# A change to a kernel

A Trainium2 kernel in raw Bass. Each change is traced through the code before it is run; then its result is given, and at the end why.

## The inputs

From the reference program:

~~~python
D_MODEL = 1024
BATCH = 1
SEQ = 2048
DEPTH = 2
CHUNK = 64
N_A_LAYERS = DEPTH // 2
N_B_LAYERS = DEPTH - N_A_LAYERS
RET_HEADS = 4
RET_QK_DIM = D_MODEL // RET_HEADS
RET_V_DIM = 2 * RET_QK_DIM
RET_WIDTH = RET_HEADS * RET_V_DIM
SWA_HEADS = 16
SWA_KV_HEADS = 2
SWA_GROUP = SWA_HEADS // SWA_KV_HEADS
SWA_HEAD_DIM = 64
SWA_WIDTH = SWA_HEADS * SWA_HEAD_DIM
WINDOW = 128
WINDOW_CHUNKS = WINDOW // CHUNK
ROPE_THETA = 10000.0
EPS = 1e-6
NEG_INF = -1e30
kernel_name = "yoco_retention_swa_sink_hybrid"
_drawn_inputs = setup_inputs
def setup_inputs(seed: int = 0) -> dict:
    key = jax.random.key(seed)
    ks = jax.random.split(key, 12)
    f32 = jnp.float32
    x = jax.random.normal(ks[0], (BATCH, SEQ, D_MODEL), f32)
    ret_norm = 1.0 + 0.02 * jax.random.normal(ks[1], (N_A_LAYERS, D_MODEL), f32)
    ret_w_in = jax.random.normal(ks[2], (N_A_LAYERS, D_MODEL, 2 * D_MODEL + 2 * RET_WIDTH), f32) * D_MODEL ** -0.5
    ret_w_out = jax.random.normal(ks[3], (N_A_LAYERS, RET_WIDTH, D_MODEL), f32) * RET_WIDTH ** -0.5
    kv_norm = 1.0 + 0.02 * jax.random.normal(ks[4], (D_MODEL,), f32)
    w_kv = jax.random.normal(ks[5], (D_MODEL, 2 * SWA_KV_HEADS * SWA_HEAD_DIM), f32) * D_MODEL ** -0.5
    swa_norm = 1.0 + 0.02 * jax.random.normal(ks[6], (N_B_LAYERS, D_MODEL), f32)
    swa_w_in = jax.random.normal(ks[7], (N_B_LAYERS, D_MODEL, 2 * SWA_WIDTH), f32) * D_MODEL ** -0.5
    swa_sinks = 2.0 + jax.random.normal(ks[8], (N_B_LAYERS, SWA_HEADS), f32)
    swa_w_out = jax.random.normal(ks[9], (N_B_LAYERS, SWA_WIDTH, D_MODEL), f32) * SWA_WIDTH ** -0.5
    final_norm = 1.0 + 0.02 * jax.random.normal(ks[10], (D_MODEL,), f32)
    return {"x": x, "ret_norm": ret_norm, "ret_w_in": ret_w_in, "ret_w_out": ret_w_out,
            "kv_norm": kv_norm, "w_kv": w_kv, "swa_norm": swa_norm, "swa_w_in": swa_w_in,
            "swa_sinks": swa_sinks, "swa_w_out": swa_w_out, "final_norm": final_norm}
def setup_inputs(seed=0):
    import zlib
    import numpy as np
    out = dict(_drawn_inputs(seed))
    spreads = {}
    factors = {'kv_norm': 8.0, 'swa_norm': 8.0, 'swa_sinks': 8.0, 'final_norm': 2.923}
    for name, (base, spread) in spreads.items():
        noise = np.random.default_rng([zlib.crc32(name.encode()), seed]).standard_normal(out[name].shape)
        drawn = base * np.exp(spread * noise) if base else spread * noise
        out[name] = __import__('jax').numpy.asarray(drawn.astype(out[name].dtype))
    for name, factor in factors.items():
        out[name] = (out[name] * factor).astype(out[name].dtype)
    return out
~~~

## The kernel

This version passes the check below. Parts that the changes do not touch are left out, as marked.

~~~python
from contextlib import ExitStack
import numpy as np
import concourse.bass as bass
from concourse import mybir
F32 = mybir.dt.float32
F32R = mybir.dt.float32r
I32 = mybir.dt.int32
ALU = mybir.AluOpType
ACT = mybir.ActivationFunctionType
AX_X = mybir.AxisListType.X
P = 128
SEQ, D = 2048, 1024
BT = 512
BLOCKS = SEQ // BT
TT = BT // P
KT = D // P
HEADS, DK, DV = 4, 256, 512
RC = 256
SH, SKV, SD = 16, 2, 64
CH = 64
NCH = BT // CH
EPS = 1e-6
X_ORDER = (4, 5, 6, 7, 0, 1, 2, 3)
NEG = -1e30
CHUNK = 2048
HEAD_CHUNKS = 8
POST_CHUNKS = 14
KV, Q0, Q1, O0 = 0, 1, 5, 10
GATE_CHUNK = [3, 3, 4, 4, 7, 7, 8, 9]
HALF_CHUNKS = (8, 9)
STEP_CHUNK = {0: 6, 3: 7, 7: 8, 10: 9, 12: 10, 15: 11}
BLOCK_CHUNKS = HEADS * HEAD_CHUNKS + POST_CHUNKS
class Count:
    def __init__(self, sem, head=0, post=0, unit=1, credit=0):
        self.sem, self.head, self.post = sem, head, post
        self.unit, self.credit = unit, credit
        self.total = HEADS * head + post
class Place:
    def __init__(self, section, b=0, h=None):
        self.section, self.b, self.h = section, b, h
    def __call__(self, c, n):
        if self.section == "start":
            return n * c.unit
        base = c.credit + n
        if self.section == "post":
            base += HEADS * c.head
        assert base > 0
        value = self.b * (c.total * c.unit) + base * c.unit
        if self.section == "head" and c.head:
            value = value + self.h * (c.head * c.unit)
        return value
def build(nc, x, x_t, stream, rope_a, rope_b, mask, ident, ret_cols, gains, sinks, fnorm, out):
    with ExitStack() as ctx:
        def sb(name, shape, dt=F32):
            return ctx.enter_context(nc.sbuf_tensor(name, shape, dt))
        def count(name, **kw):
            return Count(ctx.enter_context(nc.semaphore(name)), **kw)
        ps = ctx.enter_context(nc.psum_tensor("ps", [P, 8, 512], F32))
# ... lines 59 to 62 left out
        split_w = nc.dram_tensor("split_w", [BLOCK_CHUNKS * P, 2, CHUNK], F32, kind="Internal").ap()
# ... lines 64 to 67 left out
        kwin = sb("kwin", [P, SKV, 10, CH])
# ... lines 69 to 77 left out
        nprev = sb("nprev", [P, 1])
# ... lines 79 to 94 left out
        mx = sb("mx", [P, 4])
        mxs = sb("mxs", [P, 4])
        nm = sb("nm", [P, 2, 4])
# ... lines 98 to 116 left out
        on = ff[:, 0:2048].rearrange("p (t e) -> p t e", t=TT)
# ... lines 118 to 120 left out
        qt = ff[:, 0:4096].rearrange("p (i n f c) -> p i n f c", i=2, n=NCH, f=4)
        sgt = ff[:, 4096:8192].rearrange("p (f t) -> p f t", f=KT)
        probs = ff[:, 8192:9216].rearrange("p (a j k) -> p a j k", a=2, j=4)
# ... lines 124 to 222 left out
        qk_masked = count("qk_masked", post=2)
        mx_done = count("row_max", post=16)
# ... lines 225 to 227 left out
        e_done = count("exps", post=16)
# ... lines 229 to 244 left out
        INITS, CONSTS = 6, 4
        passed = ctx.enter_context(nc.semaphore("waits_passed"))
        block = ctx.enter_context(nc.Block())
        def chunk_view(c, kt):
            return [w[c % 2].rearrange("p (k n) -> p k n", k=kt) for w in (whi, wlo)]
        def chunk_gain(n):
            c = n - HEADS * HEAD_CHUNKS
            if c < 0 or c >= O0:
                return None
            if c == KV:
                return 1, 0, KT, CHUNK
            if c in (Q0, Q0 + 1, Q1, Q1 + 1):
                return 2, 4 * ((c - Q0) % 2), 4, CHUNK
            return 2, 0, KT, CHUNK // 2 if c in HALF_CHUNKS else CHUNK
        @block.sync
        def _(sp):
            sp.dma_start(gain[:, :, :], gains).then_inc(gain_loaded.sem, 16)
            def width(n):
                return CHUNK // 2 if n - HEADS * HEAD_CHUNKS in HALF_CHUNKS else CHUNK
            def raw_source(n):
                post = n - HEADS * HEAD_CHUNKS
                row = n - (post > HALF_CHUNKS[0])
                first = CHUNK // 2 if post == HALF_CHUNKS[1] else 0
                return stream[row * P:(row + 1) * P, first:first + width(n)]
            def store_chunk(n):
                sp.wait_ge(w_ready[n % 2].sem, 16 * (n // 2 + 1))
                sp.dma_start(split_w[n * P:(n + 1) * P, :, 0:width(n)],
                             whl[n % 2][:, :, 0:width(n)].bitcast(F32)).then_inc(w_stored[n % 2].sem, 16)
            for n in range(BLOCK_CHUNKS):
# ... lines 274 to 276 left out
                if n == 0:
                    for dst, src in ((idt[:, :], ident), (rcol[:, :], ret_cols), (tri[:, :], mask), (sink[:, :, :], sinks)):
                        sp.dma_start(dst, src).then_inc(consts.sem, 16)
                if n >= 1:
                    store_chunk(n - 1)
            store_chunk(BLOCK_CHUNKS - 1)
            for i in range(2):
                sp.wait_ge(w_stored[i].sem, 16 * (BLOCK_CHUNKS // 2))
            def load_split(at, c, src, width):
                sp.wait_ge(w_used.sem, at(w_used, c - 1))
                sp.dma_start(whl[c % 2][:, :, 0:width].bitcast(F32), src).then_inc(w_ready[c % 2].sem, 16)
            with sp.Fori(1, BLOCKS) as b:
                with sp.Fori(0, HEADS) as h:
# ... lines 290 to 297 left out
        def _(pool):
# ... lines 299 to 302 left out
            pool.memset(ones[:, :], 1.0).then_inc(inits.sem, 1)
            pool.memset(nprev[:, :], NEG).then_inc(inits.sem, 1)
            pool.wait_ge(mhalf_set.sem, 1)
            pool.wait_ge(gain_loaded.sem, 16)
            def x_root(n):
                cols = slice(4, 16) if n else slice(0, 4)
                pool.wait_ge(xms_done.sem, n + 1)
                pool.tensor_tensor(xall[:, cols], xms[:, cols], mhalf[:, cols], ALU.pow).then_inc(xrstd_done.sem, 1)
            def h_root(at, n):
                pool.wait_ge(ms_done.sem, at(ms_done, n))
                pool.tensor_tensor(rstd[:, :], ms[:, :], mhalf[:, 0:4], ALU.pow).then_inc(rstd_done.sem, 1)
# ... lines 314 to 328 left out
            def o_root(at):
                pool.wait_ge(o_var.sem, at(o_var, 1))
                pool.tensor_tensor(ors[:, :], ov2[:, :], mhalf[:, 0:4], ALU.pow).then_inc(o_rstd.sem, 1)
# ... lines 332 to 359 left out
        def _(pe):
            def three(dst, lhs, rhs, start, stop):
                pe.matmul(dst, lhs[0], rhs[0], start=start, stop=False)
                pe.matmul(dst, lhs[0], rhs[1], start=False, stop=False)
                return pe.matmul(dst, lhs[1], rhs[0], start=False, stop=stop)
            def over_tokens(t, bank, c, width, xs, first_kt, kts, start, stop):
                w = chunk_view(c, kts)
                for k in range(kts):
                    tok = slice(t * P, (t + 1) * P)
                    mm = three(ps[:, bank, 0:width], [v[:, first_kt + k, tok] for v in xs],
                               [v[:, k, 0:width] for v in w], start and k == 0, stop and k == kts - 1)
                return mm
            xs = [xhi, xlo]
            def w_wait(at, c):
                pe.wait_ge(w_ready[c % 2].sem, at(w_ready[c % 2], c // 2 + 1))
            def next_rms_row(at, bank):
                pe.wait_ge(xdiag_done.sem, at(xdiag_done, 1))
                for t in range(TT):
                    mm = pe.matmul(ps[:, bank, t * P:(t + 1) * P], rdiag[:, t, :], idt[:, :], start=True, stop=True)
                mm.then_inc(xrow_mm.sem, 1)
            def one_block(b, first, last):
# ... lines 381 to 428 left out
                    def update(c, times=1):
                        for d in range(2):
                            for k in range(2):
                                t = 2 * c + k
                                mm = three(ps[:, 2 * c + d, :], [v[:, t, d * P:(d + 1) * P] for v in kthl],
                                           [v[:, t, :] for v in vhl], k == 0, k == 1)
                            if first and c == 0 and d == 0:
                                mm.then_inc(o_cross.sem, 1)
                        mm.then_inc(u_mm.sem, times)
                    def cross(t):
                        for d in range(2):
                            mm = three(ps[:, 4 + t, :], [v[:, d, t * P:(t + 1) * P] for v in qhl],
                                       [v[:, d, :] for v in rhl], d == 0, False)
                        return mm
                    def inner(t, alone=False):
                        c = t // 2
                        for k in range(t % 2 + 1):
                            mm = three(ps[:, 4 + t, :], [v[:, c, k, (t % 2) * P:(t % 2 + 1) * P] for v in shl],
                                       [v[:, 2 * c + k, :] for v in vhl], alone and k == 0, k == t % 2)
                        mm.then_inc(o_mm.sem, 1)
# ... lines 449 to 465 left out
                    def transpose_y(t):
                        pe.wait_ge(y_done.sem, at(y_done, t + 1))
                        for e in range(4):
                            tr = pe.transpose(ps[:, 4 + t, e * P:(e + 1) * P], on[:, t, e * P:(e + 1) * P], idt[:, :])
                        tr.then_inc(yt_mm.sem, 1)
# ... lines 471 to 493 left out
                if first:
                    one_head(0, True)
                with pe.Fori(1 if first else 0, HEADS) as h:
                    one_head(h)
# ... lines 498 to 507 left out
                for k in range(KT):
                    if k in (0, 4, 5, 6, 7):
                        pe.wait_ge(x_lo.sem, at(x_lo, max(k + 1, 4)))
                    for t in range(TT):
                        mm = three(ps[:, t, 0:256], [v[:, k, t * P:(t + 1) * P] for v in xs],
# ... lines 513 to 515 left out
                def query_tile(i, half, t):
                    mm = over_tokens(t, (4 if i == 0 else 0) + t, Q0 + half, BT, xs, 4 * half, 4, half == 0, half == 1)
                    if half == 1 and t < 3:
                        mm.then_inc(q2_mm.sem, 1)
                    elif t == 3:
                        mm.then_inc(w_used.sem, 1)
                def transpose_q(i, t):
                    pe.wait_ge(q2_rot.sem, at(q2_rot, 2 * (4 * i + t + 1)))
                    for f in range(4):
                        tr = pe.transpose(ps[:, (4 if i == 0 else 0) + t, f * P:(f + 1) * P],
                                          qrot[:, f * P:(f + 1) * P], idt[:, :])
                    tr.then_inc(q2_tr.sem, 1)
# ... lines 528 to 536 left out
                for t in range(TT):
                    mm = pe.matmul(ps[:, 1, t * P:(t + 1) * P], rdiag[:, t, :], idt[:, :], start=True, stop=True)
                mm.then_inc(rrow_mm.sem, 1)
                w_wait(at, Q0 + 2 - 1)
# ... lines 541 to 547 left out
                def gate_half(f, half):
                    c = GATE_CHUNK[f]
                    if half == 0 and GATE_CHUNK[f - 1] != c:
                        w_wait(at, c)
                    width = CHUNK // 2 if c in HALF_CHUNKS else CHUNK
                    w = [v[c % 2][:, 0:width].rearrange("p (k n) -> p k n", k=KT) for v in (whi, wlo)]
                    col = 0 if c in HALF_CHUNKS else (f % 2) * P
                    for k in range(4 * half, 4 * half + 4):
                        mm = three(ps[:, f % 4, :], [v[:, k, col:col + P] for v in w],
                                   [v[:, k, :] for v in xs], k == 0, k == KT - 1)
                    if half == 1:
                        mm.then_inc(g2_mm.sem if f in (0, 2, 4) else w_used.sem, 1)
                for f in range(4):
                    if f == 0:
                        pe.wait_ge(k_win.sem, at(k_win, 4))
                    if f == 1:
                        pe.wait_ge(rrow_done.sem, at(rrow_done, 1))
                    gate_half(f, 0)
                    gate_half(f, 1)
                    if f == 0:
                        transpose_q(0, 3)
                def scores(s):
                    i, n = divmod(s, NCH)
                    if n == 0:
                        pe.wait_ge(q2_out.sem, at(q2_out, 4 * (i + 1)))
                    if s >= 2:
                        pe.wait_ge(e_done.sem, at(e_done, s - 1))
                    step = 6 if n % 2 else 5
                    for r in range(2):
                        mm = pe.matmul(ps[:, 4 + s % 2, r * 256:(r + 1) * 256],
                                       qt[:, i, n, 2 * r:2 * r + 2, :].rearrange("p f c -> p (f c)"),
                                       kwin[:, :, n // 2:n // 2 + step + 1:step, :], start=True, stop=True)
                    mm.then_inc(qk.sem, 1)
                def transpose_p(s):
                    pe.wait_ge(p_done.sem, at(p_done, s + 1))
                    if s >= 1:
                        pe.wait_ge(pt_lo.sem, at(pt_lo, s))
                    for j in range(4):
                        tr = pe.transpose(ps[:, 6, j * P:(j + 1) * P], probs[:, s % 2, j, :], idt[:, :])
                    tr.then_inc(p_tr.sem, 1)
                def values(s):
                    n = s % NCH
                    pe.wait_ge(pt_lo.sem, at(pt_lo, s + 1))
                    if s >= 1:
                        pe.wait_ge(y2.sem, at(y2, 2 * s))
                    if s == 0:
                        pe.wait_ge(v_win.sem, at(v_win, 2))
                    three(ps[:, 7, :], [vwin[:, w, n % 2, n // 2, :] for w in range(2)],
                          [v[:, s % 2, :] for v in pthl], True, True).then_inc(pv.sem, 1)
                def window_out(n, half, t):
                    w = chunk_view(2 * half + n, 4)
                    for k in range(4):
                        mm = three(ps[:, 4 * n + t, :], [v[:, 4 * half + k, t * P:(t + 1) * P] for v in y2hl],
                                   [v[:, k, :] for v in w], half == 0 and k == 0, half == 1 and k == 3)
                    if t == 3:
                        mm.then_inc(w_used.sem, 1)
                    elif half == 1:
                        mm.then_inc(o2_mm.sem, 1)
                def filler(s):
                    if s == 0:
                        w_wait(at, Q1)
                    if s < 2:
                        pe.wait_ge(g2_scaled.sem, at(g2_scaled, 2 * s + 2))
                        query_tile(1, 0, 2 * s)
                        query_tile(1, 0, 2 * s + 1)
                    elif s < 6:
                        if s == 2:
                            w_wait(at, Q1 + 2 - 1)
                        query_tile(1, 1, s - 2)
                    elif s < 14:
                        f, half = divmod(s - 6 + 8, 2)
                        if half == 0:
                            pe.wait_ge(q2_out.sem, at(q2_out, f + 1))
                        gate_half(f, half)
                    else:
                        if s == 14:
                            w_wait(at, O0)
                            pe.wait_ge(y2_lo.sem, at(y2_lo, 4))
                        pe.wait_ge(g2_scaled.sem, at(g2_scaled, s - 14 + 5))
                        window_out(0, 0, s - 14)
                for s in range(16 + 2):
                    if s < 16:
                        scores(s)
                    if 4 <= s < 8:
                        transpose_q(1, s - 4)
                    if s >= 16:
                        filler(s)
                    if s >= 2:
                        values(s - 2)
                    if 1 <= s < 17:
                        transpose_p(s - 1)
                    if s < 16:
                        filler(s)
                w_wait(at, O0 + 2 - 1)
                pe.wait_ge(e_done.sem, at(e_done, 16))
                for t in range(TT):
                    if t == 2:
                        pe.wait_ge(pt_lo.sem, at(pt_lo, 16))
                    if t == 3:
                        pe.wait_ge(y2.sem, at(y2, 32))
                    window_out(1, 0, t)
                pe.wait_ge(y2_lo.sem, at(y2_lo, 8))
                for n in range(2):
                    w_wait(at, O0 + 3 + n - 1)
                    for t in range(TT):
                        window_out(n, 1, t)
                        if n == 0 and t == 3 and not last:
                            pe.wait_ge(h2_add.sem, at(h2_add, 1))
                            next_rms_row(at, 0)
            one_block(0, True, False)
            with pe.Fori(1, BLOCKS - 1) as b:
                one_block(b, False, False)
            one_block(BLOCKS - 1, False, True)
        @block.scalar
        def _(act):
            def square_sums(at, final):
                for t in range(TT):
                    if final:
                        act.wait_ge(h2_add.sem, at(h2_add, 5 + t))
                    act.activation(squares[:, t, :], hres[:, t, :], ACT.Square, accum_out=ssq[:, t:t + 1]).then_inc(sq_sum.sem, 1)
            def load_xt(i, blk):
                act.dma_start(xt[:, 4 * i:4 * i + 4, :],
                              x_t[bass.ds(blk * P, P), i * 4 * BT:(i + 1) * 4 * BT].rearrange("p (k t) -> p k t", k=4)
                              ).then_inc(xt_loaded[i].sem, 16)
            def load_ropes(blk):
                act.dma_start(cosa[:, :, :], rope_a[bass.ds(blk * P, P), :].rearrange("p (a t) -> p a t", a=2)).then_inc(ropes_loaded.sem, 16)
                act.dma_start(cosb[:, :, :], rope_b[bass.ds(blk * P, P), :].rearrange("p (a t) -> p a t", a=2)).then_inc(ropes_loaded.sem, 16)
            def load_x(blk):
                act.dma_start(hres[:, :, :], x[bass.ds(blk * BT, BT), :].rearrange("(t p) d -> p t d", p=P)).then_inc(x_loaded.sem, 16)
            def next_hi(at, half):
                act.wait_ge(xt_loaded[half].sem, at(xt_loaded[half], 1))
                for k in range(4 * half, 4 * half + 4):
                    act.activation(xhi[:, k, :], xt[:, k, :], ACT.Copy, scale=gain[:, 0, k:k + 1]).then_inc(x_hi.sem, 1)
            def load_rows(blk):
                act.dma_start(xtok, x[blk * BT:(blk + 1) * BT, :].rearrange("(t p) d -> p t d", p=P)).then_inc(xtok_loaded.sem, 16)
            def row_squares(blk):
                act.wait_ge(xtok_loaded.sem, 16 * blk)
                for t in range(TT):
                    ins = act.activation(xtok[:, t, :], xtok[:, t, :], ACT.Square, accum_out=xssq[:, 4 * blk + t:4 * blk + t + 1])
                ins.then_inc(xsq_sum.sem, 1)
# ... lines 688 to 700 left out
            def store_out(blk):
                for t in range(TT):
                    act.wait_ge(fin.sem, Place("post", blk)(fin, t + 1))
                    act.dma_start(out[bass.ds(blk * BT + t * P, P), :], hres[:, t, :]).then_inc(out_stored.sem, 16)
            def one_block(b, first, last):
                def one_head(h, seam=False):
                    at = Place("head", b, h)
                    col = lambda n: rcol[:, bass.ds(h * 16 + n, 1)]
                    st = state[:, bass.ds(h * (2 * DV), 2 * DV)]
                    act.wait_ge(o_mm.sem, at(o_mm, 0))
# ... lines 711 to 749 left out
                    def yt_to_hi(t):
                        act.wait_ge(yt_mm.sem, at(yt_mm, t + 1))
                        act.activation(ythl[0][:, :, t * P:(t + 1) * P], ps[:, 4 + t, :].rearrange("p (e c) -> p e c", e=4),
                                       ACT.Copy).then_inc(yt_hi.sem, 1)
                    act.wait_ge(o_bias.sem, at(o_bias, 1))
                    for t in range(TT):
                        act.activation(on[:, t, :], ps[:, 4 + t, :], ACT.Identity, scale=oscale[:, t:t + 1],
                                       bias=obias[:, t:t + 1]).then_inc(o_norm.sem, 1)
                    for t in range(TT):
                        if t < 3:
# ... lines 760 to 769 left out
                else:
                    one_head(0, True)
                    with act.Fori(1, HEADS) as h:
                        one_head(h)
# ... lines 774 to 777 left out
                square_sums(at, False)
                act.activation(kwin[:, :, 5, :], kwin[:, :, 9, :], ACT.Copy).then_inc(k_carry.sem, 1)
                act.wait_ge(k_parts.sem, at(k_parts, 2))
                act.wait_ge(v_carry.sem, at(v_carry, 1))
# ... lines 782 to 784 left out
                act.wait_ge(k_carry.sem, at(k_carry, 1))
                for g in range(SKV):
                    rows = slice(g * SD, (g + 1) * SD)
                    for odd in range(2):
                        act.activation(kwin[rows, g, 6 * odd:6 * odd + 4, :],
                                       ps[rows, 0, :].rearrange("p (t o c) -> p t o c", t=TT, o=2)[:, :, odd, :],
                                       ACT.Copy).then_inc(k_win.sem, 1)
                act.wait_ge(rrow_mm.sem, at(rrow_mm, 1))
                act.activation(rrow, ps[:, 1, :], ACT.Copy).then_inc(rrow_done.sem, 1)
                def store_q(i, t):
                    act.wait_ge(q2_tr.sem, at(q2_tr, 4 * i + t + 1))
                    act.activation(qt[:, i, 2 * t:2 * t + 2, :, :],
                                   ps[:, (4 if i == 0 else 0) + t, :].rearrange("p (f n c) -> p n f c", f=4, n=2),
                                   ACT.Copy, scale=SD ** -0.5).then_inc(q2_out.sem, 1)
                def gate_silu(f):
                    act.wait_ge(g2_scaled.sem, at(g2_scaled, f + 1))
                    act.activation(sgt[:, f, :], sgt[:, f, :], ACT.Silu).then_inc(g2_silu.sem, 1)
                for t in range(TT):
                    store_q(0, t)
                for f in range(4):
                    gate_silu(f)
                def split_y(f):
                    act.activation(y2hl[0][:, f, :], sgt[:, f, :], ACT.Copy).then_inc(y2_hi.sem, 1)
                for s in range(18):
                    if s < 16:
                        act.wait_ge(nm_done.sem, at(nm_done, s + 1))
                        if s >= 2:
                            act.wait_ge(p_tr.sem, at(p_tr, s - 1))
                        for j in range(4):
                            act.activation(probs[:, s % 2, j, :], ps[:, 4 + s % 2, j * P:(j + 1) * P], ACT.Exp, bias=nm[:, s % 2, j:j + 1],
                                           accum_out=esum[:, s % 2, j:j + 1])
                        act.wait_ge(sd_done.sem, at(sd_done, s + 1))
                        act.activation(esk[:, s % 2, :], sd[:, s % 2, :], ACT.Exp).then_inc(e_done.sem, 1)
                    if 4 <= s < 8:
                        store_q(1, s - 4)
                    if s >= 1 and s < 17:
                        act.wait_ge(p_tr.sem, at(p_tr, s))
                        if s >= 3:
                            act.wait_ge(pv.sem, at(pv, s - 2))
                        act.activation(pthl[0][:, (s - 1) % 2, :], ps[:, 6, :], ACT.Copy).then_inc(pt_hi.sem, 1)
                    if s == 16:
                        for f in range(4, 8):
                            gate_silu(f)
                    if s in (10, 11):
                        if s == 10:
                            act.wait_ge(y2.sem, at(y2, 16))
                        split_y(2 * (s - 10))
                        split_y(2 * (s - 10) + 1)
                    if s == 16:
                        if not last:
                            act.wait_ge(qk.sem, at(qk, 16))
                            load_xt(1, b + 1)
                            act.wait_ge(g2_scaled.sem, at(g2_scaled, 8))
                            load_ropes(b + 1)
# ... lines 839 to 843 left out
                if not last:
                    load_xt(0, b + 1)
                    next_hi(at, 1)
                    next_hi(at, 0)
                square_sums(at, True)
                if last:
                    store_out(b)
            one_block(0, True, False)
            with act.Fori(1, BLOCKS - 1) as b:
                one_block(b, False, False)
            one_block(BLOCKS - 1, False, True)
            act.wait_ge(out_stored.sem, 16 * (1 + 4 * BLOCKS))
        @block.vector
        def _(dve):
            def less_hi(dst, src, hi, c):
                return dve.tensor_tensor(dst, src, hi.bitcast(F32), ALU.subtract).then_inc(c.sem, 1)
            def scaled_less_hi(dst, src, scale, hi, c):
                return dve.scalar_tensor_tensor(dst, src, scale, hi.bitcast(F32), ALU.mult, ALU.subtract).then_inc(c.sem, 1)
            def mean_square(at, n, squares):
                dve.wait_ge(sq_sum.sem, at(sq_sum, squares))
                dve.tensor_scalar(ms[:, :], ssq[:, :], 1.0 / D, EPS, ALU.mult, ALU.add).then_inc(ms_done.sem, 1)
            def spread(root, c):
                dve.tensor_tensor(rdiag, ones[:, :].unsqueeze(1).broadcast_to([P, TT, P]),
                                  root[:, :].unsqueeze(2).broadcast_to([P, TT, P]), ALU.mult).then_inc(c.sem, 1)
            def next_root(at, blk):
                dve.tensor_copy(xrstd[:, :], xall[:, bass.ds(blk * 4, 4)]).then_inc(vcol_step.sem, 1)
                dve.wait_ge(vcol_step.sem, at(vcol_step, 1))
                dve.tensor_tensor(vcol[:, :, :], rcol[:, :].rearrange("p (h c) -> p h c", h=HEADS)[:, :, 0:4],
                                  xrstd[:, :].unsqueeze(1).broadcast_to([P, HEADS, 4]), ALU.mult).then_inc(vcol_done.sem, 1)
                spread(xrstd, xdiag_done)
            def scale_ropes(at, bank):
                dve.wait_ge(ropes_loaded.sem, at(ropes_loaded, 2))
                dve.wait_ge(xrow_mm.sem, at(xrow_mm, 1))
                dve.tensor_tensor(cosa[:, :, :], cosa[:, :, :], ps[:, bank:bank + 1, :].broadcast_to([P, 2, BT]),
                                  ALU.mult).then_inc(ropes_scaled.sem, 1)
            def next_lo(at, first, n):
                k = X_ORDER[n]
                dve.wait_ge(x_hi.sem, at(x_hi, first + n + 1))
                scaled_less_hi(xlo[:, k, :], xt[:, k, :], gain[:, 0, k:k + 1], xhi[:, k, :], x_lo)
            def split_chunk(n):
                dve.wait_ge(w_hi.sem, n + 1)
                if chunk_gain(n) is None:
                    ins = dve.tensor_tensor(wlo[n % 2], raw[n % 2][:, :], whi[n % 2].bitcast(F32), ALU.subtract)
                else:
                    norm, first_kt, kts, width = chunk_gain(n)
                    lo, hi, src = [v[:, 0:width].rearrange("p (k n) -> p k n", k=kts) for v in (wlo[n % 2], whi[n % 2], raw[n % 2])]
                    for k in range(kts):
                        ins = dve.scalar_tensor_tensor(lo[:, k, :], src[:, k, :], gain[:, norm, first_kt + k:first_kt + k + 1],
                                                       hi[:, k, :].bitcast(F32), ALU.mult, ALU.subtract)
                ins.then_inc(w_ready[n % 2].sem, 16)
            dve.memset(state[:, :], 0.0).then_inc(inits.sem, 1)
            dve.memset(kwin[:, :, :, :], 0.0).then_inc(inits.sem, 1)
            at = Place("start")
            split_chunk(0)
            for n in range(KT):
                next_lo(at, 0, n)
            dve.wait_ge(xsq_sum.sem, 1)
            dve.tensor_scalar(xms[:, 0:4], xssq[:, 0:4], 1.0 / D, EPS, ALU.mult, ALU.add).then_inc(xms_done.sem, 1)
            split_chunk(1)
            dve.wait_ge(consts.sem, 16 * CONSTS)
# ... lines 904 to 907 left out
            def norm_tile(blk, t, roots):
                dve.wait_ge(rstd_done.sem, Place("post", blk)(rstd_done, roots))
                dve.scalar_tensor_tensor(hres[:, t, :], hres[:, t, :], rstd[:, t:t + 1], fn[:, :],
                                         ALU.mult, ALU.mult).then_inc(fin.sem, 1)
            def final_norm(blk):
                dve.wait_ge(fn_loaded.sem, Place("post", blk)(fn_loaded, 1))
                for t in range(TT):
                    norm_tile(blk, t, 2)
            def one_block(b, first, last):
                def one_head(h, seam=False):
                    at = Place("head", b, h)
                    n0 = h * HEAD_CHUNKS if first else None
                    if first and h > 0:
                        split_chunk(n0 + 1)
                    col = lambda n, m=1: rcol[:, bass.ds(h * 16 + n, m)]
                    st = state[:, bass.ds(h * (2 * DV), 2 * DV)]
                    r_flat = [r.rearrange("p d e -> p (d e)") for r in rhl]
                    def rope(n, dst):
                        both = [P, 2, BT]
                        dve.tensor_tensor(rot, ps[:, 2 * n:2 * n + 2, :], cosa[:, 0:1, :].broadcast_to(both), ALU.mult).then_inc(rope_mul.sem, 1)
                        dve.tensor_tensor(sinp, ps[:, 2 * n:2 * n + 2, :], cosa[:, 1:2, :].broadcast_to(both), ALU.mult).then_inc(rope_mul.sem, 1)
                        dve.wait_ge(rope_mul.sem, at(rope_mul, 2 * n + 2))
                        dve.tensor_tensor(dst[:, 0, :], rot[:, 0, :], sinp[:, 1, :], ALU.subtract).then_inc(rope_rot.sem, 1)
                        dve.tensor_tensor(dst[:, 1, :], rot[:, 1, :], sinp[:, 0, :], ALU.add).then_inc(rope_rot.sem, 1)
                    dve.wait_ge(ropes_scaled.sem, at(ropes_scaled, 0))
                    dve.wait_ge(w_used.sem, at(w_used, 1))
# ... lines 934 to 967 left out
                    def state_update(c, times=1):
                        dve.wait_ge(u_mm.sem, at(u_mm, c + 1))
                        dve.wait_ge(r_lo.sem, at(r_lo, c + 1))
                        dve.scalar_tensor_tensor(st, st, col(12), ps[:, 2 * c:2 * c + 2, :].rearrange("p d e -> p (d e)"),
                                                 ALU.mult, ALU.add).then_inc(a_new.sem, times)
                    def statistics(t):
                        dve.wait_ge(o_mm.sem, at(o_mm, t + 1))
                        dve.bn_stats(bst[:, t, :], ps[:, 4 + t, :]).then_inc(o_stat.sem, 1)
                        dve.wait_ge(o_stat.sem, at(o_stat, t + 1))
                        dve.sem_inc(passed, 1)
                        dve.bn_aggr(mv[:, t, :], bst[:, t, :]).then_inc(o_mv.sem, 1)
# ... lines 979 to 992 left out
                    dve.wait_ge(o_var1.sem, at(o_var1, 1))
                    dve.tensor_scalar(ov2[:, :], ov[:, :], EPS, None, ALU.add).then_inc(o_var.sem, 1)
                    dve.wait_ge(o_rstd.sem, at(o_rstd, 1))
                    dve.tensor_tensor(oscale[:, :], ors[:, :], col(8, 4), ALU.mult).then_inc(o_scale.sem, 1)
                    dve.wait_ge(o_scale.sem, at(o_scale, 1))
                    dve.scalar_tensor_tensor(obias[:, :], mv[:, :, 0], -1.0, oscale[:, :], ALU.mult, ALU.mult).then_inc(o_bias.sem, 1)
                    def gate_y(t):
                        dve.wait_ge(o_norm.sem, at(o_norm, t + 1))
                        dve.wait_ge(g_silu.sem, at(g_silu, t + 1))
                        dve.tensor_tensor(on[:, t, :], on[:, t, :], sg[:, t, :], ALU.mult).then_inc(y_done.sem, 1)
                    def split_yt(t):
                        dve.wait_ge(yt_hi.sem, at(yt_hi, t + 1))
                        less_hi(ythl[1][:, :, t * P:(t + 1) * P], ps[:, 4 + t, :].rearrange("p (e c) -> p e c", e=4),
                                ythl[0][:, :, t * P:(t + 1) * P], yt_lo)
                    def add_to_h(n, t):
                        if t < 3:
                            dve.wait_ge(out_mm.sem, at(out_mm, 3 * n + t + 1))
                        else:
                            dve.wait_ge(w_used.sem, at(w_used, 7 + n))
                        cols = hres[:, t, n * 512:(n + 1) * 512]
                        dve.tensor_tensor(cols, cols, ps[:, 4 * n + t, :], ALU.add).then_inc(h_add.sem, 1)
                    if first:
                        split_chunk(n0 + 6)
                    if first and h == 3:
                        dve.wait_ge(xsq_sum.sem, 4)
                        dve.tensor_scalar(xms[:, 4:16], xssq[:, 4:16], 1.0 / D, EPS, ALU.mult, ALU.add).then_inc(xms_done.sem, 1)
                    dve.wait_ge(x_loaded.sem, at(x_loaded, 0))
                    gate_y(0)
# ... lines 1021 to 1040 left out
                else:
                    one_head(0, True)
                    with dve.Fori(1, HEADS) as h:
                        one_head(h)
                n0 = HEADS * HEAD_CHUNKS
                at = Place("post", b)
                dve.tensor_copy(vwin[SD:P, :, 0, 0, :], vwin[SD:P, :, 1, 3, :].bitcast(F32)).then_inc(v_carry.sem, 1)
                for k in range(KT):
                    dve.wait_ge(x_hi.sem, at(x_hi, k + 1))
# ... lines 1050 to 1065 left out
                dve.wait_ge(k_parts.sem, at(k_parts, 2))
                halves = lambda v, g: v.rearrange("p (g a c) -> p g a c", g=g, a=2)
                r, q = halves(qrot, 8), halves(qsin, 8)
                dve.tensor_tensor(r[:, :, 0, :], r[:, :, 0, :], q[:, :, 1, :], ALU.subtract).then_inc(k_rot.sem, 1)
                dve.tensor_tensor(r[:, :, 1, :], r[:, :, 1, :], q[:, :, 0, :], ALU.add).then_inc(k_rot.sem, 1)
                for t in range(TT):
                    dve.wait_ge(v2_hi.sem, at(v2_hi, t + 1))
# ... lines 1073 to 1075 left out
                dve.wait_ge(v2_lo.sem, at(v2_lo, 4))
                dve.tensor_copy(vwin[0:SD, :, 0], vwin[0:SD, :, 1].bitcast(F32)).then_inc(v_win.sem, 1)
                dve.tensor_copy(vwin[SD:P, :, 0, 1:4, :], vwin[SD:P, :, 1, 0:3, :].bitcast(F32)).then_inc(v_win.sem, 1)
                def rope_q(i, t):
                    m = 4 * i + t
# ... lines 1081 to 1090 left out
                    else:
                        dve.wait_ge(q2_rot.sem, at(q2_rot, 2 * m))
                    src = ps[:, (4 if i == 0 else 0) + t, :].rearrange("p (g c) -> p g c", c=32)
                    r, q = qrot, qsin
                    for dst, a in ((r, 0), (q, 1)):
                        dve.tensor_tensor(dst.rearrange("p (g c) -> p g c", c=32), src,
                                          cosb[:, a, t * 32:(t + 1) * 32].unsqueeze(1).broadcast_to([P, 16, 32]),
                                          ALU.mult).then_inc(q2_parts.sem, 1)
                    dve.wait_ge(q2_parts.sem, at(q2_parts, 2 * m + 2))
                    r, q = halves(r, 8), halves(q, 8)
                    dve.tensor_tensor(r[:, :, 0, :], r[:, :, 0, :], q[:, :, 1, :], ALU.subtract).then_inc(q2_rot.sem, 1)
                    dve.tensor_tensor(r[:, :, 1, :], r[:, :, 1, :], q[:, :, 0, :], ALU.add).then_inc(q2_rot.sem, 1)
                def scale_gate(f):
                    if f in (0, 2, 4):
                        dve.wait_ge(g2_mm.sem, at(g2_mm, f // 2 + 1))
                    else:
                        dve.wait_ge(w_used.sem, at(w_used, GATE_CHUNK[f] + 1))
                    dve.tensor_tensor(sgt[:, f, :], ps[:, f % 4, :], rrow, ALU.mult).then_inc(g2_scaled.sem, 1)
                for t in range(TT):
                    if first and t == 1:
                        split_chunk(n0 + 3)
                    rope_q(0, t)
                dve.wait_ge(rrow_done.sem, at(rrow_done, 1))
                if first:
                    split_chunk(n0 + 4)
                for f in range(4):
                    if first and f == 2:
                        split_chunk(n0 + Q1)
                    scale_gate(f)
                def row_max(s):
                    i, n = divmod(s, NCH)
                    src = ps[:, 4 + s % 2, :].rearrange("p (j k) -> p j k", j=4)
                    dve.wait_ge(qk.sem, at(qk, s + 1))
                    if n == 0:
                        dve.wait_ge(nprev_set.sem, at(nprev_set, 0))
                        dve.tensor_scalar(src[:, :, CH:2 * CH], src[:, :, CH:2 * CH], nprev[:, 0:1], None, ALU.add).then_inc(qk_masked.sem, 1)
                        dve.wait_ge(qk_masked.sem, at(qk_masked, i + 1))
                    if s >= 1:
                        dve.wait_ge(mxs_done.sem, at(mxs_done, s))
                        dve.wait_ge(sd_done.sem, at(sd_done, s))
                    dve.tensor_reduce(mx[:, :], src, AX_X, ALU.max).then_inc(mx_done.sem, 1)
                    dve.wait_ge(mx_done.sem, at(mx_done, s + 1))
                    dve.tensor_tensor(mxs[:, :], mx[:, :], sink[:, i, :], ALU.max).then_inc(mxs_done.sem, 1)
                    dve.wait_ge(mxs_done.sem, at(mxs_done, s + 1))
                    dve.tensor_scalar(nm[:, s % 2, :], mxs[:, :], -1.0, None, ALU.mult).then_inc(nm_done.sem, 1)
                    dve.tensor_tensor(sd[:, s % 2, :], sink[:, i, :], mxs[:, :], ALU.subtract).then_inc(sd_done.sem, 1)
                def probabilities(s):
                    dve.wait_ge(e_done.sem, at(e_done, s + 1))
                    if s >= 1:
                        dve.wait_ge(p_done.sem, at(p_done, s))
                    dve.tensor_tensor(den[:, :], esum[:, s % 2, :], esk[:, s % 2, :], ALU.add).then_inc(den_done.sem, 1)
                    dve.wait_ge(den_done.sem, at(den_done, s + 1))
                    dve.reciprocal(rinv[:, :], den[:, :]).then_inc(rinv_done.sem, 1)
                    dve.wait_ge(rinv_done.sem, at(rinv_done, s + 1))
                    dve.tensor_tensor(probs[:, s % 2], probs[:, s % 2], rinv[:, :].unsqueeze(2).broadcast_to([P, 4, P]), ALU.mult).then_inc(p_done.sem, 1)
                def split_pt(s):
                    dve.wait_ge(pt_hi.sem, at(pt_hi, s + 1))
                    less_hi(pthl[1][:, s % 2, :], ps[:, 6, :], pthl[0][:, s % 2, :], pt_lo)
                def gate(s):
                    i, n = divmod(s, NCH)
                    dve.wait_ge(pv.sem, at(pv, s + 1))
                    for g in range(SKV):
                        rows = slice(g * SD, (g + 1) * SD)
                        o = ps[rows, 7, :].rearrange("p (r g f c) -> p r g f c", r=2, g=2, f=2)[:, :, g]
                        to = (sgt if i == 0 else held)[rows, 0:4, n * CH:(n + 1) * CH].rearrange("p (r f) c -> p r f c", r=2)
                        if i == 0:
                            dve.tensor_tensor(to, o, to, ALU.mult).then_inc(y2.sem, 1)
                        else:
                            dve.tensor_copy(to, o).then_inc(y2.sem, 1)
                def split_y(f):
                    dve.wait_ge(y2_hi.sem, at(y2_hi, f + 1))
                    less_hi(y2hl[1][:, f, :], sgt[:, f, :], y2hl[0][:, f, :], y2_lo)
                for s in range(18):
# ... lines 1164 to 1182 left out
                    if first and s in STEP_CHUNK:
                        split_chunk(n0 + STEP_CHUNK[s])
                dve.memset(nprev[:, :], 0.0).then_inc(nprev_set.sem, 1)
                dve.wait_ge(y2.sem, at(y2, 32))
                dve.wait_ge(g2_silu.sem, at(g2_silu, 8))
# ... lines 1188 to 1200 left out
                def add_to_h2(n, t):
                    if t < 3:
                        dve.wait_ge(o2_mm.sem, at(o2_mm, 3 * n + t + 1))
                    else:
                        dve.wait_ge(w_used.sem, at(w_used, O0 + 3 + n))
                    cols = hres[:, t, n * 512:(n + 1) * 512]
                    dve.tensor_tensor(cols, cols, ps[:, 4 * n + t, :], ALU.add).then_inc(h2_add.sem, 1)
                for t in range(TT):
                    add_to_h2(0, t)
# ... lines 1210 to 1216 left out
                else:
                    def mean_square_of(t):
                        dve.wait_ge(sq_sum.sem, at(sq_sum, 5 + t))
                        dve.tensor_scalar(ms[:, t:t + 1], ssq[:, t:t + 1], 1.0 / D, EPS, ALU.mult, ALU.add).then_inc(ms_done.sem, 1)
                    add_to_h2(1, 0)
                    add_to_h2(1, 1)
# ... lines 1223 to 1232 left out
                    norm_tile(b, 3, 5)
            one_block(0, True, False)
            with dve.Fori(1, BLOCKS - 1) as b:
                one_block(b, False, False)
            one_block(BLOCKS - 1, False, True)
def tables():
    def rope(dim):
        inv = (1.0 / (np.float32(10000.0) ** (np.arange(0, dim, 2, dtype=np.float32) / np.float32(dim)))).astype(np.float32)
        ang = (np.arange(SEQ, dtype=np.float32)[:, None] * inv[None, :]).astype(np.float32)
        return np.cos(ang), np.sin(ang)
# ... lines 1243 to 1272 left out
    rows = inputs["swa_w_out"][0].reshape(SKV, SH // SKV, SD, D).transpose(1, 0, 2, 3).reshape(D, D)
# ... lines 1274 to 1289 left out
def kernel(**inputs):
    import concourse.bacc as bacc
    from concourse.bass_utils import run_bass_kernel_spmd as run
    nc = bacc.Bacc("TRN2", target_bir_lowering=False, num_devices=1, dynamic_dma_scratch_size=1024)
    given = {k: np.asarray(v) for k, v in inputs.items()}
    arrays = {k: np.ascontiguousarray(v) for k, v in lay_out(given).items()}
    arrays.update({k: np.ascontiguousarray(v, dtype=np.float32) for k, v in tables().items()})
    aps = {k: nc.dram_tensor(f"in_{k}", list(v.shape), F32, kind="ExternalInput").ap() for k, v in arrays.items()}
    res = nc.dram_tensor("out_0", [SEQ, D], F32, kind="ExternalOutput").ap()
    build(nc, out=res, **aps)
    r = run(nc, [{f"in_{k}": v for k, v in arrays.items()}], core_ids=[0])
    return r.results[0]["out_0"].reshape(1, SEQ, D)
~~~

## The check

Each version is built for the chip and then run in the instruction-level simulator with its race detector on. The run must end, and the outputs must be finite and agree with the reference within bounds. A version can fail by a data race, a semaphore race, a deadlock, NaN or inf, wrong values, a read of memory that it has not written, or a refusal by the build. The simulator fills memory that was never written with NaN and refuses most reads of bytes that still belong to an earlier tile.

## Change 1, to the kernel above

~~~diff
--- before.py
+++ after.py
@@ -570,13 +570,15 @@
                     i, n = divmod(s, NCH)
                     if n == 0:
                         pe.wait_ge(q2_out.sem, at(q2_out, 4 * (i + 1)))
-                    if s >= 2:
-                        pe.wait_ge(e_done.sem, at(e_done, s - 1))
+                    if s >= 1:
+                        pe.wait_ge(e_done.sem, at(e_done, s))
                     step = 6 if n % 2 else 5
                     for r in range(2):
-                        mm = pe.matmul(ps[:, 4 + s % 2, r * 256:(r + 1) * 256],
-                                       qt[:, i, n, 2 * r:2 * r + 2, :].rearrange("p f c -> p (f c)"),
-                                       kwin[:, :, n // 2:n // 2 + step + 1:step, :], start=True, stop=True)
+                        for g in range(SKV):
+                            rows, at_r = slice(g * SD, (g + 1) * SD), (s % 2) * 256 + r * P
+                            mm = pe.matmul(ps[:, 4 + g, at_r:at_r + P],
+                                           qt[rows, i, n, 2 * r:2 * r + 2, :].rearrange("p f c -> p (f c)"),
+                                           kwin[rows, g, n // 2:n // 2 + step + 1:step, :], start=True, stop=True)
                     mm.then_inc(qk.sem, 1)
                 def transpose_p(s):
                     pe.wait_ge(p_done.sem, at(p_done, s + 1))
@@ -626,16 +628,16 @@
                         pe.wait_ge(g2_scaled.sem, at(g2_scaled, s - 14 + 5))
                         window_out(0, 0, s - 14)
                 for s in range(16 + 2):
-                    if s < 16:
-                        scores(s)
-                    if 4 <= s < 8:
-                        transpose_q(1, s - 4)
                     if s >= 16:
                         filler(s)
                     if s >= 2:
                         values(s - 2)
                     if 1 <= s < 17:
                         transpose_p(s - 1)
+                    if s < 16:
+                        scores(s)
+                    if 4 <= s < 8:
+                        transpose_q(1, s - 4)
                     if s < 16:
                         filler(s)
                 w_wait(at, O0 + 2 - 1)
@@ -811,7 +813,7 @@
                         if s >= 2:
                             act.wait_ge(p_tr.sem, at(p_tr, s - 1))
                         for j in range(4):
-                            act.activation(probs[:, s % 2, j, :], ps[:, 4 + s % 2, j * P:(j + 1) * P], ACT.Exp, bias=nm[:, s % 2, j:j + 1],
+                            act.activation(probs[:, s % 2, j, :], ps[:, 4 + j % 2, (s % 2) * 256 + (j // 2) * P:(s % 2) * 256 + (j // 2 + 1) * P], ACT.Exp, bias=nm[:, s % 2, j:j + 1],
                                            accum_out=esum[:, s % 2, j:j + 1])
                         act.wait_ge(sd_done.sem, at(sd_done, s + 1))
                         act.activation(esk[:, s % 2, :], sd[:, s % 2, :], ACT.Exp).then_inc(e_done.sem, 1)
@@ -1119,16 +1121,17 @@
                     scale_gate(f)
                 def row_max(s):
                     i, n = divmod(s, NCH)
-                    src = ps[:, 4 + s % 2, :].rearrange("p (j k) -> p j k", j=4)
+                    src = ps[:, 4:6, (s % 2) * 256:(s % 2 + 1) * 256].rearrange("p g (r k) -> p r g k", r=2)
+                    pairs = lambda v: v.rearrange("p (r g) -> p r g", r=2)
                     dve.wait_ge(qk.sem, at(qk, s + 1))
                     if n == 0:
                         dve.wait_ge(nprev_set.sem, at(nprev_set, 0))
-                        dve.tensor_scalar(src[:, :, CH:2 * CH], src[:, :, CH:2 * CH], nprev[:, 0:1], None, ALU.add).then_inc(qk_masked.sem, 1)
+                        dve.tensor_scalar(src[:, :, :, CH:2 * CH], src[:, :, :, CH:2 * CH], nprev[:, 0:1], None, ALU.add).then_inc(qk_masked.sem, 1)
                         dve.wait_ge(qk_masked.sem, at(qk_masked, i + 1))
                     if s >= 1:
                         dve.wait_ge(mxs_done.sem, at(mxs_done, s))
                         dve.wait_ge(sd_done.sem, at(sd_done, s))
-                    dve.tensor_reduce(mx[:, :], src, AX_X, ALU.max).then_inc(mx_done.sem, 1)
+                    dve.tensor_reduce(pairs(mx[:, :]), src, AX_X, ALU.max).then_inc(mx_done.sem, 1)
                     dve.wait_ge(mx_done.sem, at(mx_done, s + 1))
                     dve.tensor_tensor(mxs[:, :], mx[:, :], sink[:, i, :], ALU.max).then_inc(mxs_done.sem, 1)
                     dve.wait_ge(mxs_done.sem, at(mxs_done, s + 1))
~~~

### Trace

1. The diff, hunk by hunk.
- Hunk 1, `scores` (TensorE): the `e_done` wait becomes `s` for s ≥ 1. Each 128-row matmul of width 256 into bank `4 + s % 2` becomes two 64-row matmuls of width 128, `qt[rows, ...]` against `kwin[rows, g, ...]`, into bank `4 + g`, columns `(s % 2) * 256 + r * P`.
- Hunk 2, TensorE loop: `scores(s)` and `transpose_q(1, s - 4)` move behind `values(s - 2)` and `transpose_p(s - 1)`.
- Hunk 3, ScalarE: Exp j reads bank `4 + j % 2`, columns `(s % 2) * 256 + (j // 2) * P`.
- Hunk 4, `row_max` (VectorE): `src` is a 4-D view over banks 4 and 5. The mask and the reduce use it, and `mx` is viewed as `pairs`.

2. Values of the new matmuls. In the old layout, column block j = 2r + g of the bank held q-pair r against group g. The 128-row contraction kept only rows of g, because `dve.memset(kwin..., 0.0)` zeroes everything and `kwin[rows, g, 6 * odd:6 * odd + 4, :]` writes only the rows of g. The carry copies all partitions of slot 9 to slot 5, zeros included. The new matmul contracts those 64 rows alone, so the sum is equal. Slots: n = 0 gives 0 and 5, n = 1 gives 0 and 6, n = 7 gives 3 and 9. The moving operand is [64, 2, 64], 128 columns. The stationary operand is [64, 128], and the output has 128 partitions × 128 columns.

3. Legality and row tiles. Both operands start at partition 0 for g = 0 and 64 for g = 1, a matching row position. The Trainium skill, "PSUM — Partial Sum Buffer", states that different row tiles must not write one bank at the same time. Order for s = 0: bank 4 cols 0:128 (tile 0), bank 5 cols 0:128 (tile 64), bank 4 cols 128:256 (tile 0), bank 5 cols 128:256 (tile 64). Bank `4 + g` belongs to one row tile only. Neighbouring full-array instructions write banks 6, 7 and 0 to 3. Each score matmul has `start=True, stop=True`. A start clears bits, not data, so the r = 0 result survives the r = 1 start. The single increment on the last matmul covers all four: the Trainium skill, "TensorE: Matmul & The Clock Gate", states that matmuls complete in program order.

4. Index agreement. ScalarE j = 0..3 reads (bank 4, r 0), (5, 0), (4, 1), (5, 1), so g = j % 2 and r = j // 2, which is j = 2r + g. For s = 1 the columns are 256:384 and 384:512, as `at_r` writes them. `src` is ordered `p r g k` and `mx` is ordered `p (r g)`, so `mx[:, j]` matches. The mask covers `CH:2 * CH` of every 128 block, the slot-5 keys, as before. `src` has partition plus three free dims. The g step of 512 elements reaches the next bank in the same partition, which is the intended place. One PSUM tensor input appears per VectorE instruction.

5. Does TensorE write banks 4/5 while another engine reads them? Both banks now serve every step, so the parity gives no bank separation. `scores(s)` waits `e_done ≥ s`, the increment of step s − 1 on `activation(esk..., Exp)`. That instruction follows the four PSUM Exps on the strict-FIFO ScalarE queue and carries the increment itself. The tighter chain is VectorE `probabilities(s - 1)`, then `p_done`, then `transpose_p(s - 1)`, which now precedes `scores(s)` and starts from the same `e_done`. The VectorE reduce of step s − 1 precedes `mx_done`, `mxs_done`, `nm_done`, which ScalarE awaits before those Exps. So all reads of step s − 1 are upstream of `e_done = s`. Check s = 1: waits 1. s = 8: waits 8 and `q2_out ≥ 8`. s = 15: waits 15.

6. VectorE against ScalarE on banks 4/5. `row_max(s)` waits `qk ≥ s + 1`, which follows `e_done ≥ s`, so the Exps of s − 1 are behind it. The Exps of s wait `nm_done ≥ s + 1`, after the reduce. The in-place mask at s = 0, 8 lies between `qk` and `qk_masked`. The three engines take the banks strictly in turn.

7. First step and last step. `scores(0)` now also writes bank 5. It waits `q2_out ≥ 4`, so all four `store_q(0, t)` reads of banks 4 to 7 are done; `rope_q` reads precede `q2_rot`, which the transposes awaited. At the end, `window_out(1, 0, t)` for banks 4 and 5 stands behind `pe.wait_ge(e_done.sem, at(e_done, 16))`, unchanged and sufficient for both banks.

8. Deadlock, TensorE against ScalarE. TensorE trip s: `values(s - 2)`, `transpose_p(s - 1)`, `scores(s)`, `transpose_q(1, s - 4)`, `filler(s)`. ScalarE trip s: Exps of s (needs `nm_done s + 1`, `p_tr s − 1`), `store_q(1, s - 4)` (needs `q2_tr`), copy of `pthl` for s − 1 (needs `p_tr s`, `pv s − 2`).
- `transpose_p(s - 1)` needs `p_done ≥ s` and `pt_lo ≥ s − 1`, both from ScalarE trip s − 1, which needs `scores(s - 1)`, `transpose_p(s - 2)`, `values(s - 3)` and `transpose_q(1, s - 5)`, all in TensorE trip s − 1.
- `values(s - 2)` needs `pt_lo ≥ s − 1`, also ScalarE trip s − 1, and `y2 ≥ 2(s − 2)`, from `gate(s - 3)` after `values(s - 3)`.
- s = 8: `q2_out ≥ 8` comes from ScalarE trip 7 after `transpose_q(1, 3)` in TensorE trip 7.
- `filler(6)` needs `q2_out ≥ 5`, from trip 4.
No cycle closes between these two engines.

9. Deadlock through VectorE. TensorE now needs `probabilities(s - 1)`, `split_pt(s - 2)` and `gate(s - 3)` before `scores(s)`, while `row_max(s)` blocks until `scores(s)` completes. If VectorE issued `row_max(s)` ahead of any of those three, the run would hang. The VectorE order is in lines 1164 to 1182, which are left out, so the printed lines do not decide it. `row_max(s)` waits only on its own earlier counts and `qk`; it does not force either order. The `rope_q(1, t)` calls that feed `transpose_q(1, t)` are not printed either, nor is the place of `scale_gate(4..7)`.

10. Other effects of the reorder. `values` and `transpose_p` touch banks 7 and 6 under their own waits, which are unchanged. `transpose_q(1, t)` still comes after `query_tile(1, 1, t)` of trip t + 2 and before `filler`. No wait was removed, and no buffer grew.

11. Weighing. Values, indices, operand legality, row-tile separation and bank turn-taking all close on printed lines. The riskiest new access is the TensorE write to banks 4 and 5 following the previous step's reads, closed by `pe.wait_ge(e_done.sem, at(e_done, s))`. The one open point is the hang of step 9, which turns on the unprinted VectorE order and is not shown by any printed line. On what is printed, the forecast is a pass, with deadlock as the first alternative.

Verdict before the run: it passes the check (chance of passing: 57 in 100).

### Result

The version passed the check. It also gave the right result on a Trainium2 chip.

## Why change 1 passed

A near version failed with a data race:

~~~text
PsumBankConflict: PSUM bank conflict (core 0): PE WRITE(ps) and the earlier PE WRITE(ps) both use PSUM bank 4, partitions 0-31, and nothing orders them: the earlier instruction is PE instruction #2293 and engine PE is only synchronized with PE instructions through #2220. PSUM collision: two Tensor Engine matmuls from different row tiles (stationary operands at SBUF partitions 0 and 64, tiling mode 64x128) write the same PSUM bank quadrant (partitions 0-127 and 0-127) without ordering. The PE array runs different row tiles of one tiling mode concurrently; on trn2 this is NRT error 1004 (PSUM_COLLISION) at 4 or more fp32 columns per matmul and silently wrong sums at 1-2 columns.
[cut]
~~~

From that version to this one (the hunks that bear on the fault; 4 others are left out):

~~~diff
--- before.py
+++ after.py
@@ -571,11 +571,11 @@
                     if n == 0:
                         pe.wait_ge(q2_out.sem, at(q2_out, 4 * (i + 1)))
-                    if s >= 2:
-                        pe.wait_ge(e_done.sem, at(e_done, s - 1))
+                    if s >= 1:
+                        pe.wait_ge(e_done.sem, at(e_done, s))
                     step = 6 if n % 2 else 5
                     for r in range(2):
                         for g in range(SKV):
-                            rows = slice(g * SD, (g + 1) * SD)
-                            mm = pe.matmul(ps[:, 4 + s % 2, r * 256 + g * P:r * 256 + (g + 1) * P],
+                            rows, at_r = slice(g * SD, (g + 1) * SD), (s % 2) * 256 + r * P
+                            mm = pe.matmul(ps[:, 4 + g, at_r:at_r + P],
                                            qt[rows, i, n, 2 * r:2 * r + 2, :].rearrange("p f c -> p (f c)"),
                                            kwin[rows, g, n // 2:n // 2 + step + 1:step, :], start=True, stop=True)
~~~

The weak place is the split of each score matmul into two 64-row matmuls, `qt[rows, ...]` against `kwin[rows, g, ...]`, with operands at partitions 0 and 64. These are two row tiles. The deciding rule is in the Trainium skill, "PSUM — Partial Sum Buffer": different row tiles must not write one bank at the same time, and software has to keep them apart. The message states the same rule and the same symptoms, so the two agree.

The near version wrote `ps[:, 4 + s % 2, r * 256 + g * P:...]`, so both values of `g` went to one bank, back to back, with no wait. The message names bank 4, partitions 0 and 64 and tiling mode 64x128. Instructions #2293 and the later write are likely two `scores` matmuls of an even step. At 128 columns each, the message gives error 1004 on trn2; that chip run is not shown. The original kernel used the same bank safely because each matmul spanned all 128 rows, a single tile.

`ps[:, 4 + g, at_r:at_r + P]` gives each row tile its own bank. Both banks now serve every step, so `pe.wait_ge(e_done.sem, at(e_done, s))` holds the writes until the previous step's reads finish. The new banks with the old `s - 1` wait: not run.

The trace in hindsight. Step 3 decided it: bank `4 + g` belongs to one row tile. Steps 5 and 6 closed the turn-taking of the engines on banks 4 and 5.

Step 8 is false in one item: ScalarE trip s − 1 needs "`values(s - 3)`", "all in TensorE trip s − 1". That trip waits `pv` ≥ s − 3, which `values(s - 4)` meets, in TensorE trip s − 2. The finding of no cycle stands.

Step 9 rested on the left-out VectorE loop and left the hang open. The run ended, in the simulator and on the chip, so that hang did not occur. Its sentence that `row_max(s)` "waits only on its own earlier counts and `qk`" leaves out `dve.wait_ge(nprev_set.sem, at(nprev_set, 0))` at s = 0 and 8. That wait asks for no count of the current block, so it forces no order inside the loop and the open point stood.

To carry over. When a 128-row matmul is split into matmuls on partition ranges such as 0 to 63 and 64 to 127, check that each row tile writes its own PSUM bank or is ordered by a wait or an explicit drain. If the bank index then stops alternating by step, check that the writer waits for the readers of the step just before.
